# A change to a kernel

A Trainium2 kernel in raw Bass. Each change is traced through the code before it is run; then its result is given, and at the end why.

## The inputs

From the reference program:

~~~python
D_MODEL = 1024
BATCH = 1
SEQ = 1024
DEPTH = 1
N_MIXERS = 2
N_HGRN_LAYERS = (DEPTH + N_MIXERS - 1) // N_MIXERS
N_ATTN_LAYERS = (DEPTH - 1 + N_MIXERS - 1) // N_MIXERS
HGRN_HEAD_DIM = 128
HGRN_HEADS = D_MODEL // HGRN_HEAD_DIM
HGRN_CHUNK = 64
ATTN_HEADS = 16
ATTN_HEAD_DIM = D_MODEL // ATTN_HEADS
DILATED_GROUPS = ((128, 1), (512, 4), (2048, 16))
N_GROUPS = len(DILATED_GROUPS)
ATTN_BLOCK = 128
MLP_HIDDEN = 4 * D_MODEL
NORM_EPS = 1e-6
MIX_WIDTH = D_MODEL
CONV_WIDTH = MIX_WIDTH // 2
CONV_GROUPS = 8
CONV_K = 3
RET_WIDTH = MIX_WIDTH - CONV_WIDTH
RET_HEADS = 4
RET_HEAD_DIM = RET_WIDTH // RET_HEADS
RET_CHUNK = 128
ROPE_BASE = 10000.0
D_FF = 4 * D_MODEL
IN_COLS = 3 * CONV_WIDTH + 4 * RET_WIDTH
_drawn_inputs = setup_inputs
def setup_inputs(seed=0):
    out = dict(first_inputs(seed))
    for name, value in second_inputs(seed + 1).items():
        if name != "x":
            out[name + "_2"] = value
    return out
def setup_inputs(seed=0):
    import zlib
    import numpy as np
    out = dict(_drawn_inputs(seed))
    spreads = {}
    factors = {'hgrn_out_norm': 3.254, 'ret_norm_g_2': 3.215, 'norm_mlp': 2.721, 'conv_norm_g_2': 2.883}
    for name, (base, spread) in spreads.items():
        noise = np.random.default_rng([zlib.crc32(name.encode()), seed]).standard_normal(out[name].shape)
        drawn = base * np.exp(spread * noise) if base else spread * noise
        out[name] = __import__('jax').numpy.asarray(drawn.astype(out[name].dtype))
    for name, factor in factors.items():
        out[name] = (out[name] * factor).astype(out[name].dtype)
    return out
~~~

## The kernel

This version passes the check below. Parts that the changes do not touch are left out, as marked.

~~~python
from contextlib import ExitStack
import numpy as np
import concourse.bass as bass
from concourse import mybir
ALU = mybir.AluOpType
ACT = mybir.ActivationFunctionType
F32 = mybir.dt.float32
F32R = mybir.dt.float32r
U8 = mybir.dt.uint8
P = 128
D = 1024
S = 1024
KT = D // P
HALF = 512
NH = S // HALF
BLK = 128
NB = S // BLK
# ... lines 18 to 23 left out
HEADS1 = D // P
HEADS2 = 4
CONV_TILES = 4
# ... lines 27 to 36 left out
X_WINO = 4
B12 = 7
SWAPPED = (T2, T3, T4)
# ... lines 40 to 63 left out
T_NORM4 = T_NORM3 + 2
# ... lines 65 to 73 left out
        first = T_HGRN if n == 1 else T_HGRN2 + len(HG_ORDER) * (n - 2)
# ... lines 75 to 90 left out
    n, stride, first = step
# ... lines 92 to 97 left out
    n, stride, first = step
# ... lines 99 to 101 left out
def build(nc, stream, x_t, gains, conv_w, lower_bound, head_rows, head_scalars, rope, ident_in, ones_in, masks_in, x_park, op_park, out_t):
    with ExitStack() as ctx:
        cursor = [(nc.sbuf_base + 2047) // 2048 * 2048]
        def place(name, shape, dtype=F32, at=None):
            size = int(np.prod(shape[1:])) * (1 if dtype == U8 else 4)
# ... lines 107 to 114 left out
        def sem(name):
            return ctx.enter_context(nc.semaphore(name))
        KB = 1024
        at_x, at_r0, at_r1 = room(32 * KB), room(88 * KB), room(64 * KB)
        x_res = place("x_res", [P, KT, S], at=at_x)
# ... lines 120 to 130 left out
        sq_sum = place("sq_sum", [P, NH, HALF], at=at_sum)
# ... lines 132 to 134 left out
        work = place("work", [P, 4, HALF], at=at_work)
# ... lines 136 to 141 left out
        ident = place("ident", [P, P])
        ones = place("ones", [P, 3])
        gain = place("gain", [P, 9, KT])
        lb = place("lb", [P, 5, KT])
        cw = place("cw", [P, 3, CONV_TILES])
        tok_rms = place("tok_rms", [P, 2, NB, 2])
        G_MIX1, G_MLP1, G_MIX2, G_MLP2, G_FINAL, G_OUT1, G_OUT2, G_END1, G_END1_MIX2 = range(9)
# ... lines 149 to 153 left out
        def h_part(b, query, half=None):
# ... lines 155 to 190 left out
        for op, m, half in ((B11, 4, 0), (T1, 4, 1), (B21, 6, 0), (B22, 6, 1)):
# ... lines 192 to 223 left out
        prod_ps = ctx.enter_context(nc.psum_tensor("prod_ps", [P, 4, HALF], F32))
        side_ps = ctx.enter_context(nc.psum_tensor("side_ps", [P, 2, S], F32))
# ... lines 226 to 237 left out
        evac = sem("evac")
        side_done = sem("side_done")
# ... lines 240 to 244 left out
        x_landed = [[sem(f"x{half}_landed{k}") for k in range(KT)] for half in range(NH)]
# ... lines 246 to 249 left out
        x_parked = [sem(f"x_parked{n}") for n in range(len(SWAPPED))]
        x_back = [sem(f"x_back{n}") for n in range(len(SWAPPED))]
        op_parked = sem("op_parked")
        op_back = [sem(f"op_back{n}") for n in range(len(SWAPPED))]
# ... lines 254 to 274 left out
        sq_ready = sem("sq_ready")
        norm_sum = sem("norm_sum")
        var_ready = sem("var_ready")
        root_ready = sem("root_ready")
# ... lines 279 to 286 left out
        rms_widened = sem("rms_widened")
        states_ready = sem("states_ready")
        o_kept = sem("o_kept")
        o_normed = sem("o_normed")
        o_squared = sem("o_squared")
        v_t_ready = sem("v_t_ready")
# ... lines 293 to 298 stand in the diff
        banks = [prod_ps[:, n] for n in range(4)] + [side_ps[:, 0, 0:HALF], side_ps[:, 0, HALF:S]]
        inv_ps = side_ps[:, 1]
        near_banks = [banks[n] for n in (0, 1, 2, 3)]
        far_banks = [banks[n] for n in (4, 1, 5, 3)]
        bank_a, bank_b, bank_c = [banks[4], banks[2]], banks[5], banks[3]
        near_h = [stage[:, n] for n in range(4)]
        far_h = [op_raw[B21 + n // 2][:, n % 2] for n in range(4)]
        def plain_h(m):
            return [plain_raw[:, m + n % 2, (n // 2) * HALF:(n // 2 + 1) * HALF] for n in range(4)]
        Y_ORDER = SWAPPED + (T1,)
        PLAIN_ORDER = [piece for m in range(0, KT, 2) for piece in ((m, 0), (m + 1, 1), (m, 1), (m + 1, 0))]
        H_ORDER = (B11, T1, T2, B21, B22, T3, T4)
        def square_home(m, half):
            if m < X_WINO:
                return x_sq[:, half]
            if m < KT - 1:
                return x_raw[:, m + 1, half * HALF:(half + 1) * HALF]
            return stage[:, 0] if half else last_sq[:]
        early_product = side_ps[:, 0, HALF:S]
# ... lines 318 to 325 stand in the diff
            def load_unit(u, slot):
                sp.dma_start(w_raw[:, slot], stream[bass.ds(u, 1)].rearrange("u p k m -> (u p) k m")
                             ).then_inc(w_landed[slot], 16)
            def load_units(first, end):
                with sp.Fori(first // 2, end // 2) as i:
                    for slot in range(2):
                        sp.wait_ge(w_split, i * 2 + (slot - 1))
                        load_unit(i * 2 + slot, slot)
            def load_first(u, part):
                ks = slice(part * KT // 4, (part + 1) * KT // 4)
                sp.dma_start(w_raw[:, u, ks], stream[u, :, ks]).then_inc(first_landed[u][part], 16)
            def load_x(half, k):
                tok = slice(half * HALF, (half + 1) * HALF)
                sp.dma_start(x_in[:, k, tok], x_t[k, :, tok]).then_inc(x_landed[half][k], 16)
# ... lines 340 to 347 left out
            sp.dma_start(ones[:], ones_in).then_inc(tables_in, 16)
            sp.dma_start(ident[:], ident_in).then_inc(tables_in, 16)
            sp.dma_start(masks_f32[:], masks_in).then_inc(tables_in, 16)
            load_units(2, U_OUT1)
            sp.wait_ge(side_done, hgrn_step(HEADS1 + 1, "back") + 1)
            def load_next(u, slot):
                sp.wait_ge(w_split, u - 1)
# ... lines 355 to 357 left out
            def park_x(n):
                sp.dma_start(x_park[n], two(n)).then_inc(x_parked[n], 16)
            def fetch_x(n):
                sp.dma_start(two(n), x_park[n]).then_inc(x_back[n], 16)
            def mlp(u_before, u0, index):
                first_group, first_up = index * GROUPS[0], index * UP_PAIRS
                def park_new(n):
                    sp.wait_ge(evac, 2 * (u_before + 2 * n + 2))
                    park_x(n)
                def fetch_behind(g, r, u, n):
                    if n < 2:
                        sp.wait_ge(up_prod, at(g, 14, 7 * (first_up + r) + (3, 5)[n]))
                    else:
                        sp.wait_ge(prod, at(g, 16, 2 * (u0 + u) + 4))
                    fetch_x(n)
                def swap(g, n):
                    sp.wait_ge(down_taken, at(g, PAIR_PRODUCTS, first_group * PAIR_PRODUCTS + pair_index(n, "P4")))
                    park_x(n)
                def fetch_op(g, n):
                    sp.wait_ge(x_parked[n], at(g, 16, 16 * (index * PARKS[0] + 2)))
                    sp.dma_start(swapped[n][:].bitcast(F32), op_park[n].rearrange("p a (k t) -> p a k t", k=2)).then_inc(op_back[n], 16)
# ... lines 379 to 404 left out
                sp.wait_ge(y_ready, 4 * index + 4)
                for n in range(len(SWAPPED)):
                    sp.dma_start(op_park[n].rearrange("p a (k t) -> p a k t", k=2), swapped[n][:].bitcast(F32)).then_inc(op_parked, 16)
                sp.wait_ge(op_parked, 16 * len(SWAPPED) * (index + 1))
                groups, down = GROUPS[index], PLAIN_DOWN[index]
                with sp.Fori(0, groups - 1) as g:
# ... lines 411 to 414 left out
                for n in range(len(SWAPPED)):
# ... lines 416 to 418 left out
                        fetch_behind(groups, 3, 6, n)
            for k in range(KT):
                u = U_OUT1 + k
                sp.wait_ge(w_split, u - 1)
                load_unit(u, u % 2)
                sp.dma_start(x_res[:, k], x_t[k]).then_inc(x_again[k], 16)
# ... lines 425 to 436 stand in the diff
                pool.wait_ge(w_landed[slot], (u - slot) * 8 + 16)
                if slot_free is not None:
                    pool.wait_ge(*slot_free)
                elif not (isinstance(u, int) and u < 2):
                    pool.wait_ge(prod, u * 2 - 2)
# ... lines 442 to 444 left out
                for part in range(4):
                    ks = slice(part * KT // 4, (part + 1) * KT // 4)
                    low = nc.gpsimd.tensor_tensor(w_lo[:, slot, ks], w_raw[:, slot, ks],
                                                  w_hi[:, slot, ks].bitcast(F32), ALU.subtract)
                low.then_inc(w_split, 1)
            def split_after_late_start(u, slot, seen):
                pool.wait_ge(w_landed[slot], (u - slot) * 8 + 16)
                pool.wait_ge(tiles_used, seen)
                early, last = slice(0, KT - 1), slice(KT - 1, KT)
# ... lines 454 to 458 left out
                nc.gpsimd.tensor_copy(w_hi[:, slot, last], w_raw[:, slot, last]).then_inc(high_made, 1)
                pool.drain()
                nc.gpsimd.tensor_tensor(w_lo[:, slot, last], w_raw[:, slot, last],
                                        w_hi[:, slot, last].bitcast(F32), ALU.subtract).then_inc(w_split, 1)
            def split_third():
# ... lines 464 to 468 left out
                for part in range(4):
                    ks = slice(part * KT // 4, (part + 1) * KT // 4)
# ... lines 471 to 507 left out
            def split_both(u, q, s2_ahead=False):
# ... lines 509 to 516 left out
                for n in range(2):
                    for slot in range(2):
                        ks = slice(4 + 2 * n, 6 + 2 * n)
# ... lines 520 to 554 left out
            for u in range(2):
                for part in range(4):
                    ks = slice(part * KT // 4, (part + 1) * KT // 4)
                    pool.wait_ge(first_landed[u][part], 16)
                    high = nc.gpsimd.tensor_copy(w_hi[:, u, ks], w_raw[:, u, ks])
# ... lines 560 to 565 left out
                    low = nc.gpsimd.tensor_tensor(w_lo[:, u, ks], w_raw[:, u, ks], w_hi[:, u, ks].bitcast(F32),
# ... lines 567 to 571 left out
            split_after_late_start(U_OUT1 + 2, 0, 1)
            split_after_late_start(U_OUT1 + 3, 1, 2)
            split_units(U_OUT1 + 4, U_MLP1)
            split_mlp(U_MLP1, 0)
            split_units(U_MLP1 + PLAIN_DOWN[0] + 2, U_OUT2 + 2)
            split_after_late_start(U_OUT2 + 2, 0, 3)
# ... lines 578 to 583 stand in the diff
                if half == 0:
                    pe.wait_ge(w_split, u + 1)
                if not (isinstance(u, int) and u < 2):
                    pe.wait_ge(evac, u * 2 + (half - 3))
            def tiles(slot, half, region, ks, count=None, into=None):
                into = prod_ps[:, 2 * slot + half] if into is None else into
                act = slice(half * HALF, (half + 1) * HALF)
                for k in ks:
                    if count is not None:
                        pe.wait_ge(*count(k, half))
                    w_h, w_l = w_hi[:, slot, k], w_lo[:, slot, k]
                    a_h, a_l = hi[region][:, k, act], lo[region][:, k, act]
                    nc.tensor.matmul(into, w_h, a_h, start=(k == 0), stop=False)
                    nc.tensor.matmul(into, w_h, a_l, start=False, stop=False)
                    last = nc.tensor.matmul(into, w_l, a_h, start=False, stop=(k == KT - 1))
                return last
            def product(u, slot, half, region, count=None, mid=None):
                begin(u, slot, half)
                tiles(slot, half, region, range(KT // 2), count)
                if mid is not None:
                    mid()
                tiles(slot, half, region, range(KT // 2, KT), count).then_inc(prod, 1)
            def by_tile_then_half(ready, before):
                return lambda k, half: (ready, before + (2 * k + half + 1))
            def late_start(u, region, count, after):
                for b in range(4):
                    begin(u + b // 2, b // 2, b % 2)
                    last = tiles(b // 2, b % 2, region, range(KT - 1), count)
                    if b % 2:
                        last.then_inc(tiles_used, 1)
                    for step in after[b]:
                        step()
                for b in range(4):
                    tiles(b // 2, b % 2, region, [KT - 1], count).then_inc(prod, 1)
# ... lines 618 to 622 left out
            def pair_free(step):
                if not (isinstance(step, int) and step < 2):
                    pe.wait_ge(side_taken[step_pair(step)], earlier_uses(step))
                return step_pair(step)
            def taken_from(step):
                pe.wait_ge(side_taken[step_pair(step)], earlier_uses(step, 2))
            def all_taken(step):
# ... lines 630 to 632 left out
            def blocks_128(pair, lhs, rhs, n=NB):
                for c in range(n):
                    mm = nc.tensor.matmul(side_ps[:, pair, c * BLK:(c + 1) * BLK], lhs(c), rhs(c),
                                          start=True, stop=True)
                mm.then_inc(side_done, 1)
            def turn(pair, src):
                for c in range(NB):
                    mm = nc.tensor.transpose(side_ps[:, pair, c * BLK:(c + 1) * BLK], src(c), ident[:])
                mm.then_inc(side_done, 1)
            def block_of(x):
                return lambda c: x[:, c * BLK:(c + 1) * BLK]
            def outputs(pair, v, scores, state, q):
                for c in range(NB):
                    dst = side_ps[:, pair, c * BLK:(c + 1) * BLK]
                    mm = nc.tensor.matmul(dst, scores[:, c], v[:, c], start=True, stop=(c == 0))
                    if c > 0:
                        mm = nc.tensor.matmul(dst, q(c), state[:, c],
                                              start=False, stop=True)
                mm.then_inc(side_done, 1)
            def sums(pair, squares, groups=slice(0, 1), chunks=range(NB), finished=True):
                n = groups.stop - groups.start
                for c in chunks:
                    mm = nc.tensor.matmul(side_ps[:, pair, c * n:(c + 1) * n], squares[:, c * BLK:(c + 1) * BLK],
                                          ones[:, groups], start=True, stop=True)
                if finished:
                    mm.then_inc(side_done, 1)
            def spread(pair, which=0, wide=None, chunks=range(NB)):
                for c in chunks:
                    src = tok_rms[:, which, c, 0:1].to_broadcast([P, P]) if wide is None else wide[:, c]
                    mm = nc.tensor.transpose(side_ps[:, pair, c * BLK:(c + 1) * BLK], src, ident[:])
                mm.then_inc(side_done, 1)
            flat_sum = sq_sum[:].rearrange("p h t -> p (h t)")
            flat_sum_g = sq_sum_g[:].rearrange("p h t -> p (h t)")
            def norm_sums(t, count, total=flat_sum, chunks=range(NB)):
                all_taken(t)
                pe.wait_ge(norm_sum, count)
# ... lines 669 to 680 left out
            def hgrn_iteration(n, par, mid_start=False, i=None):
# ... lines 682 to 686 left out
                def level(number, h, b):
# ... lines 688 to 694 left out
                    size = (1 << number) // 2
                    for j in range(NB // 2):
# ... lines 697 to 699 left out
                        mm = nc.tensor.matmul(side_ps[:, pair, j * BLK:(j + 1) * BLK], h_mix[:, j], moving,
# ... lines 701 to 752 left out
            def tiles_as_split(u, count):
                for k in range(KT):
# ... lines 755 to 758 left out
                    last = tiles(u, 0, 0, [k], count)
# ... lines 760 to 762 left out
            tiles(0, 1, 0, range(KT), x_count).then_inc(prod, 1)
            tiles(1, 1, 0, range(KT)).then_inc(prod, 2)
# ... lines 765 to 770 left out
            tiles(0, 0, 0, range(KT - 2, KT), into=early_product).then_inc(prod, 1)
# ... lines 772 to 790 left out
            def wino(into, slot, which, operand, first):
                for kk in range(2):
                    w_h, w_l = weight(slot, which, kk)
                    a_h, a_l = operand[0][:, kk], operand[1][:, kk]
                    nc.tensor.matmul(into, w_h, a_h, start=first and kk == 0, stop=False, skip_group_check=not first)
                    nc.tensor.matmul(into, w_h, a_l, start=False, stop=False, skip_group_check=not first)
                    mm = nc.tensor.matmul(into, w_l, a_h, start=False, stop=kk == 1, skip_group_check=not first)
                return mm
# ... lines 799 to 823 stand in the diff
                        nc.tensor.matmul(into, w_h, a_h, start=k == 0, stop=False)
# ... lines 825 to 838 stand in the diff
                for n in (0, 2, 3):
                    piece(n, (0, 1), h_count)
                pe.wait_ge(evac, 2 * u - 2)
                piece(1, (0, 1), h_count)
                for n in range(4):
# ... lines 844 to 858 stand in the diff
                    pe.wait_ge(w_parts, at(g, 4 * GROUP_PAIRS, 4 * (first_pair + q) + part))
                def free(g, p, name):
                    pe.wait_ge(down_taken, at(g, PAIR_PRODUCTS, first_group * PAIR_PRODUCTS + pair_index(p, name)))
                def ready(g, op):
                    pe.wait_ge(s_ready, at(g, 7, 7 * first_group + H_ORDER.index(op) + 1))
                def first(g, p):
                    parts(g, 5 + p, 1)
                    if p == 0:
                        ready(g, B11)
                        pe.wait_ge(evac, at(g, 16, 2 * (u0 + 4)))
# ... lines 869 to 871 left out
                def fourth(g, p):
                    u = u0 + 6 + p
                    pe.wait_ge(w_split, at(g, 8, u + 1))
                    pe.wait_ge(evac, at(g, 16, 2 * u + 2))
# ... lines 876 to 910 left out
                def upper(into, i, half, first, start, mid=None):
                    act = slice(half * HALF, (half + 1) * HALF)
                    for kk in range(KT - X_WINO):
# ... lines 914 to 923 left out
                        mm = nc.tensor.matmul(into, w_l, a_h, start=False, stop=kk == KT - X_WINO - 1,
                                              skip_group_check=not first)
# ... lines 926 to 928 left out
                def first_up_pair(u, into, after_p3, after_p7):
# ... lines 930 to 932 left out
                    pe.wait_ge(evac, 2 * u - 2)
# ... lines 934 to 936 left out
                    pe.wait_ge(evac, 2 * u - 1)
# ... lines 938 to 957 left out
                def up_pair(g, r, q, u, into, both_split=True, new=False, behind_down=False, fetched=False, in_last=None):
# ... lines 959 to 989 left out
                    bank = b_u
                    both(S2, T2, False, 3, y_wait=1).then_inc(up_prod, 1)
                    bank = b_w
                    both(A12, B21, True, None).then_inc(up_prod, 1)
                    copied(g, r, 3)
                    bank = b_u
                    both(S3, T3, False, 4, y_wait=2).then_inc(up_prod, 1)
                    copied(g, r, 2)
                    bank = b_v
# ... lines 999 to 1068 left out
            def ret_iteration(n, par, first=False):
# ... lines 1070 to 1073 left out
                count = by_tile_then_half(u_ready, 48) if first else None
# ... lines 1075 to 1128 left out
            roots = HEADS1 + HEADS2 + CONV_TILES + 3
            mlp(U_MLP2, 1, 80, 2 * KT, T_NORM3, 5, roots + 1)
        @block.vector
        def _(dve):
            def tokens(half):
                return slice(half * HALF, (half + 1) * HALF)
            def bank(slot, half):
                return prod_ps[:, 2 * slot + half]
            def wait_prod(u, half):
                dve.wait_ge(prod, u * 2 + (half + 1))
            def done_step(step):
                dve.wait_ge(side_done, step_number(step) + 1)
                return side_ps[:, step_pair(step)]
            def taken(step):
                return side_taken[step_pair(step)]
            def factor(t, chunks=slice(0, NB)):
                nc.vector.tensor_scalar(one_norm[:, chunks], done_step(t)[:, chunks], 1.0 / D, EPS,
                                        ALU.mult, ALU.add).then_inc(taken(t), 1)
                dve.drain()
                nc.vector.reciprocal(one_norm[:, chunks], one_norm[:, chunks]).then_inc(var_ready, 1)
# ... lines 1149 to 1159 left out
            def add_squares(half, slot, total, count):
                dve.wait_ge(sq_ready, count)
                return nc.vector.tensor_tensor(total[:, half], total[:, half], work[:, slot], ALU.add)
# ... lines 1163 to 1431 left out
            def advance_to_mlp(u0, index, gain_row, high_before, sq_before, t_norm, reload=False):
# ... lines 1433 to 1484 left out
                for n, (op, other) in enumerate(((T2, T1), (T3, B12))):
                    dve.wait_ge(x_parked[n], 16 * (index * PARKS[0] + 1))
                    for kk in range(2):
                        part = nc.vector.scalar_tensor_tensor(
# ... lines 1489 to 1513 left out
                def take(g, p, name, m, half, src):
                    if name == "P1" and p < len(SWAPPED):
                        dve.wait_ge(x_back[p], at(g, 16, 16 * (index * PARKS[0] + 1)))
                    dve.wait_ge(down_prod, at(g, PAIR_PRODUCTS, first_group * PAIR_PRODUCTS + pair_index(p, name)))
                    nc.vector.tensor_tensor(x_res[:, m, tokens(half)], src, x_res[:, m, tokens(half)],
                                            ALU.add).then_inc(down_taken, 1)
# ... lines 1520 to 1556 left out
                def sums(g, u, slot, free=None):
                    if free is None:
                        free = prod, at(g, 16, 2 * (u0 + u) - 2)
                    weight_sums(at(g, 64, (u0 + u - slot) * 8 + 16), free, slot)
# ... lines 1561 to 1697 left out
            def rotated(dst, u, slot, half):
                tok = tokens(half)
# ... lines 1700 to 1712 left out
            def ret_states(n):
# ... lines 1714 to 1716 left out
                for c in range(1, NB - 1):
                    dve.drain()
                    last = nc.vector.scalar_tensor_tensor(
# ... lines 1720 to 1737 left out
            def ret_iteration(n, par, first=False):
# ... lines 1739 to 1774 left out
                turned = done_step(step).rearrange("p (c k) -> p c k", c=NB)
                for odd in range(2):
                    last = nc.vector.tensor_scalar(r_k_t[:, odd::2], turned[:, odd::2],
# ... lines 1778 to 1807 left out
            def conv_factor(j):
                t = T_CONV + 2 * j
                nc.vector.tensor_scalar(tok_rms[:, 0].rearrange("p c g -> p (c g)"),
                                        done_step(t)[:, 0:2 * NB], 1.0 / CONV_GROUP, EPS,
                                        ALU.mult, ALU.add).then_inc(taken(t), 1)
                dve.drain()
                nc.vector.reciprocal(tok_rms[:, 0], tok_rms[:, 0]).then_inc(var_ready, 1)
            def conv_widen(j):
                dve.wait_ge(root_ready, HEADS1 + HEADS2 + 4 + j)
# ... lines 1817 to 1819 left out
            def conv_y(j):
                t, tile = T_CONV + 2 * j + 1, HEADS2 + j
                nc.vector.scalar_tensor_tensor(o_keep[:], o_keep[:], gain[:, G_OUT2, tile:tile + 1],
                                               done_step(t), ALU.mult, ALU.mult).then_inc(taken(t), 1)
# ... lines 1824 to 1835 left out
            for j in range(CONV_TILES):
# ... lines 1837 to 1855 left out
                for tap in (1, 2):
                    dve.drain()
                    nc.vector.scalar_tensor_tensor(conv_t[:], conv_u[:, tap:tap + S], cw[:, tap, j:j + 1],
                                                   conv_t[:], ALU.mult, ALU.add)
                for half in range(NH):
# ... lines 1861 to 1866 left out
                dve.drain()
                dve.sem_inc(o_kept, 1)
            conv_factor(CONV_TILES - 1)
            conv_widen(CONV_TILES - 1)
            conv_y(CONV_TILES - 1)
            advance_to_mlp(U_OUT2, 1, G_MLP2, 80, 64, T_NORM3)
# ... lines 1873 to 1924 stand in the diff
            act.dma_start(gain[:, 0:8], gains).then_inc(gains_in, 16)
            act.dma_start(lb[:, 0], lower_bound).then_inc(params_in, 16)
            act.dma_start(cw[:], conv_w).then_inc(params_in, 16)
            act.dma_start(r_c1[:], head_scalars).then_inc(params_in, 16)
            def tokens(half):
                return slice(half * HALF, (half + 1) * HALF)
            act.wait_ge(warm, 1)
            nc.scalar.activation(sig[:, 1, 0:8], sig[:, 0, 0:8], ACT.Square)
            act.wait_ge(gains_in, 16)
            def high_part(src, m, half, gain_row):
                nc.scalar.activation(hi[0][:, m, tokens(half)], src[:, m, tokens(half)], ACT.Copy,
                                     scale=gain[:, gain_row, m:m + 1]).then_inc(u_high, 1)
            def first_square(n):
                if n >= 4:
                    act.wait_ge(sq_added, n - 3)
                nc.scalar.activation(work[:, n % 4], x_in[:, n % KT, tokens(n // KT)], ACT.Square).then_inc(sq_ready, 1)
# ... lines 1941 to 1951 left out
            def root(count, view):
                act.wait_ge(var_ready, count)
                nc.scalar.activation(view, view, ACT.Sqrt).then_inc(root_ready, 1)
            for half in range(NH):
                act.wait_ge(prod, half + 1)
                nc.scalar.activation(h_v_t[0][:, tokens(half)], prod_ps[:, half], ACT.Copy).then_inc(evac, 1)
            root(1, one_norm)
            act.wait_ge(side_done, T_NORM0 + 2)
            nc.scalar.activation(inv_rms[:, HALF:S], side_ps[:, 1, HALF:S], ACT.Copy).then_inc(half_spread, 1)
            def sigmoid_g(u0, h, half):
                act.wait_ge(evac, 2 * (u0 + h) + half + 1)
                nc.scalar.activation(sig[:, half], g_in[:, half], ACT.Sigmoid).then_inc(g_sig, 1)
            def high_y(h, half, y_before):
                act.wait_ge(y_full, y_before + 2 * h + half + 1)
                nc.scalar.activation(hi[1][:, h, tokens(half)], g_in[:, half], ACT.Copy).then_inc(u_high, 1)
            def squares_o(count):
                act.wait_ge(o_kept, count - HEADS1)
                nc.scalar.activation(o_sq[:], o_keep[:], ACT.Square).then_inc(o_squared, 1)
            def gather(b, head, number):
# ... lines 1971 to 1976 left out
                nc.scalar.activation(mix[:, :, :, 1], second[:, :, 1, :, 1], ACT.Copy).then_inc(level_mixed, 1)
            def done_step(step):
                act.wait_ge(side_done, step_number(step) + 1)
                return side_ps[:, step_pair(step)]
# ... lines 1981 to 1990 left out
            def take_o(n, i=None, par=0):
                step = hgrn_step(n, "o", i, par)
                o = done_step(step)
                nc.scalar.activation(o_sq[:], o, ACT.Square).then_inc(o_squared, 1)
                nc.scalar.activation(o_keep[:], o, ACT.Copy).then_inc(taken(step), 1)
            def take_back(n, i=None, par=0):
                step = hgrn_step(n, "back", i, par)
                o_at = ho[:, n - 2] if isinstance(n, int) else ho[:, bass.ds(n - 2, 1)].rearrange("p a s -> p (a s)")
                nc.scalar.activation(o_at, done_step(step), ACT.Copy).then_inc(taken(step), 1)
                act.drain()
                act.sem_inc(heads_back, 1)
            def hgrn_iteration(n, par, i=None):
# ... lines 2003 to 2008 left out
                def q_sigmoid(half):
                    act.wait_ge(evac, g + (half + 5))
# ... lines 2011 to 2092 left out
            def advance(u0, make_operand, gain_row, with_gain=False):
                for m in range(KT):
                    for half in range(NH):
# ... lines 2096 to 2101 left out
                        if with_gain:
                            nc.scalar.activation(work[:, slot + 1], x_res[:, m, tokens(half)], ACT.Square,
                                                 scale=gain[:, G_END1, m:m + 1]).then_inc(sq_ready, 1)
# ... lines 2105 to 2123 left out
            def advance_to_mlp(u0, index, gain_row):
# ... lines 2125 to 2129 left out
                def scale(m, half):
                    op = (B21, B22)[half] if m >= 2 else (B11, T3)[half]
                    nc.scalar.activation(xop_raw[op][:, m % 2], x_res[:, m, tokens(half)], ACT.Copy,
                                         scale=gain[:, gain_row, m:m + 1]).then_inc(x_scaled, 1)
# ... lines 2134 to 2159 left out
            def mlp(u0, index, count, finish):
# ... lines 2161 to 2204 left out
                def summed(g, q, n):
                    return at(g, 2 * GROUP_PAIRS, 2 * (first_pair + q) + n)
# ... lines 2207 to 2273 left out
                def scale_new():
                    row = (G_MLP1, G_MLP2)[index]
                    for op, m, half in ((B11, 4, 0), (B12, 4, 1), (B21, 6, 0)):
                        for kk in range(2):
                            part = nc.scalar.activation(y_raw[op][:, kk], x_res[:, m + kk, tokens(half)], ACT.Copy,
                                                        scale=gain[:, row, m + kk:m + kk + 1])
# ... lines 2280 to 2318 left out
                def plain_high(n, h):
                    m = n // 4 * 2
                    k, half = PLAIN_ORDER[n]
                    nc.scalar.activation(hi[1][:, k, tokens(half)], h[2 * half + k - m], ACT.Copy).then_inc(h_high, 1)
# ... lines 2323 to 2362 left out
            with act.Fori(0, HEADS2 - 1) as n:
                ret_head(n)
            for half in range(NH):
                sigmoid_g(U_G2, 0, half)
                high_y(0, half, 2 * HEADS1)
            squares_o(HEADS1 + HEADS2)
            sigmoid_g(U_G2, 1, 0)
            root(HEADS1 + HEADS2 + 3, one_norm)
# ... lines 2371 to 2373 left out
            for h in range(2, HEADS2):
                for half in range(NH):
                    sigmoid_g(U_G2, h, half)
                    high_y(h, half, 2 * HEADS1)
            for j in range(CONV_TILES):
                squares_o(HEADS1 + HEADS2 + 1 + j)
                root(HEADS1 + HEADS2 + 4 + j, tok_rms[:, 0])
                act.wait_ge(y_full, 2 * (HEADS1 + HEADS2 + 1 + j))
                nc.scalar.activation(hi[1][:, HEADS2 + j], o_keep[:], ACT.Copy).then_inc(u_high, 2)
# ... lines 2383 to 2394 stand in the diff
    later = ("P1", "P5", "P4 of last", "P6", "P2", "P3")
    if name == "P4":
        return len(first) + len(later) * p + 3 if p < PAIRS - 1 else PAIR_PRODUCTS
    return first.index(name) + 1 if p == 0 else len(first) + len(later) * (p - 1) + later.index(name) + 1
def level_masks():
    s, t = np.arange(BLK)[:, None], np.arange(BLK)[None, :]
    out = np.zeros((BLK, 2, LEVELS - 1, BLK), np.float32)
    for n in range(LEVELS - 1):
        h = 1 << n
        mask = (s // (2 * h) == t // (2 * h)) & (s % (2 * h) < h) & (t % (2 * h) >= h)
        out[:, 0, n], out[:, 1, n] = mask, mask.T
    return out
def retention_constants():
    scale = np.float32(P ** -0.5)
    idx = np.arange(BLK, dtype=np.float32)
    rows = np.zeros((P, HEADS2, 4 * BLK), np.float32)
    scalars = np.zeros((P, HEADS2, 3), np.float32)
    for h in range(HEADS2):
        log_gamma = np.log(np.float32(1.0) - np.float32(2.0) ** np.float32(-5.0 - h))
# ... lines 2414 to 2424 left out
    half = P // 2
# ... lines 2426 to 2433 left out
def kernel(**inputs):
# ... lines 2435 to 2479 left out
    ones = np.zeros((P, 3), np.float32)
    ones[:, 0] = 1.0
    for g in range(2):
        ones[g * CONV_GROUP:(g + 1) * CONV_GROUP, 1 + g] = 1.0
    arrays = {
        "stream": stream,
        "x_t": np.ascontiguousarray(a["x"][0][TOKEN_AT].T).reshape(KT, P, S),
        "gains": np.ascontiguousarray(gains),
        "conv_w": np.ascontiguousarray(a["conv_w_2"].reshape(3, CONV_TILES, P).transpose(2, 0, 1)),
        "lower_bound": np.ascontiguousarray(by_tile(a["hgrn_lower_bound"][0])),
# ... lines 2490 to 2492 left out
        "ident": np.eye(P, dtype=np.float32),
        "ones": ones,
        "masks": level_masks(),
    }
    nc = bacc.Bacc("TRN2", target_bir_lowering=False, num_devices=1, dynamic_dma_scratch_size=1024)
    args = [nc.dram_tensor(n, v.shape, mybir.dt.from_np(v.dtype), kind="ExternalInput").ap()
            for n, v in arrays.items()]
    out_t = nc.dram_tensor("out_t", (KT, P, S), F32, kind="ExternalOutput").ap()
# ... lines 2501 to 2507 stand in the diff
~~~

## The check

Each version is built for the chip and then run in the instruction-level simulator with its race detector on. The run must end, and the outputs must be finite and agree with the reference within bounds. A version can fail by a data race, a semaphore race, a deadlock, NaN or inf, wrong values, a read of memory that it has not written, or a refusal by the build. The simulator fills memory that was never written with NaN and refuses most reads of bytes that still belong to an earlier tile. The race detector takes semaphore waits and drains, with what follows from them, as order. Queue order serves between TensorE's matmuls and transposes, except in the row-tile case below; on another engine it does not order a compute instruction's write after an earlier compute instruction's read, whatever the distance. It also counts as data races, when nothing orders them, two engines on one PSUM bank and 32-partition quadrant, reads included; two matmuls from different row tiles of one tiling mode into one bank and quadrant; and two Pool instructions in which different Q7 cores both read or both write the same 16 partitions, the cores being counted from each operand's start partition. A wait on an engine's compute instruction covers its earlier compute instructions. Most reads of SBUF or PSUM bytes last written under another tensor's name are refused, padding included.

## Change 1, to the kernel above

~~~diff
--- before.py
+++ after.py
@@ -293,6 +293,11 @@
         y_full = sem("y_full")
         heads_back = sem("heads_back")
         final_tile = sem("final_tile")
+        gained = sem("gained")
+        rms_copied = sem("rms_copied")
+        last_turned = sem("last_turned")
+        chunk_final = sem("chunk_final")
+        pool_final = sem("pool_final")
         stored = sem("stored")
         lb_step = sem("lb_step")
         one_norm = tok_rms[:, 0, :, 0]
@@ -318,8 +323,28 @@
         WARM_PRODUCTS = 2
         def half_chunks(half):
             return range(half * NB // 2, (half + 1) * NB // 2)
-        LAST_ORDER = [(m, half) for m in range(KT - 4) for half in range(NH)]
-        LAST_ORDER += [(m, half) for half in range(NH) for m in range(KT - 4, KT)]
+        QUARTER = HALF // 2
+        LAST_TILES = 4
+        LAST_ORDER = [(m, half * HALF, HALF) for m in range(KT - LAST_TILES) for half in range(NH)]
+        LAST_ORDER += [(m, first, size) for first, size in ((0, HALF), (HALF, QUARTER), (HALF + QUARTER, QUARTER))
+                       for m in range(KT - LAST_TILES, KT)]
+        WHOLE_PIECES = 2 * (KT - LAST_TILES) + LAST_TILES
+        NORM_CHUNKS = [range(0, 4), range(4, 6), range(6, 8)]
+        NORM_TOKENS = [slice(0, HALF), slice(HALF, HALF + QUARTER), slice(HALF + QUARTER, S)]
+        def last_home(n):
+            m, first, size = LAST_ORDER[n]
+            if n < WHOLE_PIECES:
+                return prod_ps[:, 2 * (m % 2) + first // HALF]
+            home = (1, 3, 0, 2)[n % LAST_TILES]
+            return prod_ps[:, home, first - HALF:first - HALF + size]
+        def last_home_was(n):
+            if n < WHOLE_PIECES:
+                m, first, _ = LAST_ORDER[n]
+                return [p for p in range(n) if LAST_ORDER[p][0] % 2 == m % 2 and LAST_ORDER[p][1] == first][-1]
+            return WHOLE_PIECES - LAST_TILES + (None, None, 2, 3)[n - WHOLE_PIECES] \
+                if WHOLE_PIECES + 2 <= n < WHOLE_PIECES + LAST_TILES else 2 * (KT - LAST_TILES) - 1
+        TURNED_TILES = 4
+        turned_homes = [banks[5], banks[1]]
         block = ctx.enter_context(nc.Block())
         @block.sync
         def _(sp):
@@ -425,12 +450,29 @@
             mlp(U_OUT1, U_MLP1, 0)
             load_units(U_MLP1 + PLAIN_DOWN[0] + 2, U_MLP2)
             mlp(U_OUT2, U_MLP2, 1)
-            for half in range(NH):
-                for k in range(KT):
-                    tok = slice(half * HALF, (half + 1) * HALF)
-                    sp.wait_ge(final_tile, half * KT + k + 1)
-                    sp.dma_start(out_t[k, :, tok], x_res[:, k, tok]).then_inc(stored, 16)
-            sp.wait_ge(stored, 16 * NH * KT)
+            def store(k, part):
+                tok = NORM_TOKENS[part]
+                sp.dma_start(out_t[k, :, tok], x_res[:, k, tok]).then_inc(stored, 16)
+            def store_two(k, part):
+                tok, ks = NORM_TOKENS[part], slice(k, k + 2)
+                sp.dma_start(out_t[ks, :, tok].rearrange("k p t -> p k t"), x_res[:, ks, tok]).then_inc(stored, 16)
+            for n in range(KT // 2):
+                sp.wait_ge(final_tile, n + 1)
+                store(n, 0)
+                sp.wait_ge(pool_final, n + 1)
+                store(KT // 2 + n, 0)
+            for n in range(KT // 2):
+                sp.wait_ge(final_tile, KT // 2 + 2 * n + 2)
+                store_two(2 * n, 1)
+            sp.wait_ge(chunk_final, 1)
+            store_two(0, 2)
+            sp.wait_ge(final_tile, KT + KT // 2 + 2)
+            store_two(TURNED_TILES, 2)
+            sp.wait_ge(chunk_final, 2)
+            store_two(2, 2)
+            sp.wait_ge(final_tile, KT + KT)
+            store_two(TURNED_TILES + 2, 2)
+            sp.wait_ge(stored, 16 * (KT + KT // 2 + 4))
         @block.gpsimd
         def _(pool):
             def split_unit(u, slot, slot_free=None):
@@ -578,6 +620,10 @@
             split_after_late_start(U_OUT2 + 3, 1, 4)
             split_units(U_OUT2 + 4, U_MLP2)
             split_mlp(U_MLP2, 1)
+            pool.wait_ge(rms_copied, 1)
+            for m in range(KT // 2, KT):
+                nc.gpsimd.scalar_tensor_tensor(x_res[:, m, 0:HALF], x_res[:, m, 0:HALF], gain[:, G_FINAL, m:m + 1],
+                                               work[:, 1], ALU.mult, ALU.mult).then_inc(pool_final, 1)
         @block.tensor
         def _(pe):
             def begin(u, slot, half):
@@ -799,25 +845,44 @@
             x_op = list(zip(xop_hi, xop_lo))
             y_op = list(zip(y_hi, y_lo))
             h_op = list(zip(op_hi, op_lo))
-            def end_sums(half):
-                t = T_NORM4 + 2 * half
-                (pair_free if half else all_taken)(t)
-                pe.wait_ge(norm_sum, 6 + half)
-                sums(t % 2, flat_sum, chunks=half_chunks(half))
-            def end_spread(half):
-                t = T_NORM4 + 2 * half + 1
-                if half == 0:
+            def end_sums(part):
+                t = T_NORM4 + 2 * part
+                (pair_free if part else all_taken)(t)
+                pe.wait_ge(norm_sum, 6 + part)
+                sums(t % 2, flat_sum, chunks=NORM_CHUNKS[part])
+            def last_sums(squares, first, base):
+                for c in NORM_CHUNKS[2]:
+                    at_c = c * BLK - first
+                    mm = nc.tensor.matmul(side_ps[:, T_NORM4 % 2, c:c + 1],
+                                          squares[:, at_c:at_c + BLK], ones[:, 0:1],
+                                          start=base and c == NORM_CHUNKS[2][0], stop=not base, skip_group_check=True)
+                return mm
+            def end_base_sums():
+                pair_free(T_NORM4 + 4)
+                pe.wait_ge(norm_sum, 8)
+                last_sums(flat_sum, 0, True)
+            def end_last_sums():
+                pe.wait_ge(sq_ready, 80 + len(LAST_ORDER))
+                last_sums(work[:, 2 * (len(LAST_ORDER) % 2)], NORM_TOKENS[2].start, False).then_inc(side_done, 1)
+            def turn_chunk(n):
+                tok = slice(NORM_TOKENS[2].start + n * BLK, NORM_TOKENS[2].start + (n + 1) * BLK)
+                for m in range(TURNED_TILES):
+                    mm = nc.tensor.transpose(turned_homes[n][:, m * BLK:(m + 1) * BLK], x_res[:, m, tok], ident[:])
+                mm.then_inc(last_turned, 1)
+            def end_spread(part):
+                t = T_NORM4 + 2 * part + 1
+                if part == 0:
                     all_taken(t)
-                pe.wait_ge(root_ready, HEADS1 + HEADS2 + CONV_TILES + 5 + half)
-                spread(t % 2, chunks=half_chunks(half))
+                pe.wait_ge(root_ready, HEADS1 + HEADS2 + CONV_TILES + 5 + part)
+                spread(t % 2, chunks=NORM_CHUNKS[part])
             def last_down(u, h_count):
                 def piece(n, ks, count=None):
-                    m, half = LAST_ORDER[n]
-                    act = slice(half * HALF, (half + 1) * HALF)
-                    into = prod_ps[:, 2 * (m % 2) + half]
+                    m, first, size = LAST_ORDER[n]
+                    act = slice(first, first + size)
+                    into = last_home(n)
                     for k in ks:
                         if count is not None:
-                            pe.wait_ge(*count(k, half))
+                            pe.wait_ge(*count(k, first // HALF))
                         at_w = 4 * (m % 2) + k
                         w_h, w_l = w_hi[:, m // 2 % 2, at_w], w_lo[:, m // 2 % 2, at_w]
                         a_h, a_l = hi[1][:, k, act], lo[1][:, k, act]
@@ -825,14 +890,10 @@
                         nc.tensor.matmul(into, w_h, a_l, start=False, stop=False)
                         mm = nc.tensor.matmul(into, w_l, a_h, start=False, stop=k == WINO - 1)
                     return mm
-                def bank_of(n):
-                    m, half = LAST_ORDER[n]
-                    return m % 2, half
                 def whole(n):
-                    m, half = LAST_ORDER[n]
+                    m = LAST_ORDER[n][0]
                     pe.wait_ge(w_split, u + m // 2 + 1)
-                    ahead = [p for p in range(n) if bank_of(p) == bank_of(n)][-1]
-                    pe.wait_ge(evac, 2 * u + ahead + 1)
+                    pe.wait_ge(evac, 2 * u + last_home_was(n) + 1)
                     piece(n, range(WINO)).then_inc(prod, 1)
                 pe.wait_ge(w_split, u + 1)
                 pe.wait_ge(evac, 2 * u - 4)
@@ -844,15 +905,24 @@
                     piece(n, (2,), h_count)
                 for n in range(4):
                     piece(n, (3,), h_count).then_inc(prod, 1)
-                for n in range(4, 13):
+                first = WHOLE_PIECES
+                for n in range(4, first + 2):
                     whole(n)
                 end_sums(0)
-                whole(13)
+                whole(first + 2)
                 end_spread(0)
-                whole(14)
-                whole(15)
+                for n in range(first + 3, first + 6):
+                    whole(n)
                 end_sums(1)
+                whole(first + 6)
                 end_spread(1)
+                whole(first + 7)
+                end_base_sums()
+                pe.wait_ge(gained, TURNED_TILES)
+                turn_chunk(0)
+                end_last_sums()
+                turn_chunk(1)
+                end_spread(2)
             def mlp(u0, index, before, h_before, t_norm, count, roots):
                 first_group, first_up, first_pair = index * GROUPS[0], index * UP_PAIRS, index * MLP_PAIRS[0]
                 def parts(g, q, part):
@@ -1873,52 +1943,69 @@
             def last_advance(u0):
                 dve.drain()
                 nc.vector.memset(sq_sum[:], 0.0)
-                tokens_of = [slice(h * NB // 2, (h + 1) * NB // 2) for h in range(NH)]
+                all_sums = sq_sum[:].rearrange("p h t -> p (h t)")
                 def take(n):
-                    m, half = LAST_ORDER[n]
-                    if half == 0 and m % 2 == 0 and m < 2 * len(SWAPPED):
+                    m, first, size = LAST_ORDER[n]
+                    if first == 0 and m % 2 == 0 and m < 2 * len(SWAPPED):
                         dve.wait_ge(x_back[m // 2], 16 * sum(PARKS))
                     dve.wait_ge(prod, 2 * u0 + n + 1)
-                    nc.vector.tensor_tensor(x_res[:, m, tokens(half)], bank(m % 2, half),
-                                            x_res[:, m, tokens(half)], ALU.add).then_inc(evac, 1)
+                    nc.vector.tensor_tensor(x_res[:, m, first:first + size], last_home(n),
+                                            x_res[:, m, first:first + size], ALU.add).then_inc(evac, 1)
                 def add(n):
-                    if n and LAST_ORDER[n - 1][1] == LAST_ORDER[n][1]:
+                    _, first, size = LAST_ORDER[n]
+                    if n and LAST_ORDER[n - 1][1] == first:
                         dve.drain()
-                    add_squares(LAST_ORDER[n][1], 2 * ((n + 1) % 2), sq_sum, 81 + n)
-                def half_summed():
+                    dve.wait_ge(sq_ready, 81 + n)
+                    total = all_sums[:, first:first + size]
+                    nc.vector.tensor_tensor(total, total, work[:, 2 * ((n + 1) % 2), 0:size], ALU.add)
+                def summed():
                     dve.drain()
                     dve.sem_inc(norm_sum, 1)
-                def finals(half, tiles):
-                    t = T_NORM4 + 2 * half + 1
-                    rms = done_step(t)[:, tokens(half)]
+                def finals(part, tiles):
+                    rms = done_step(T_NORM4 + 2 * part + 1)[:, NORM_TOKENS[part]]
                     for m in tiles:
-                        nc.vector.scalar_tensor_tensor(
-                            x_res[:, m, tokens(half)], x_res[:, m, tokens(half)], gain[:, G_FINAL, m:m + 1],
-                            rms, ALU.mult, ALU.mult).then_inc(final_tile, 1)
-                first_half = 2 * KT - 4
-                for n in range(first_half):
+                        x = x_res[:, m, NORM_TOKENS[part]]
+                        nc.vector.scalar_tensor_tensor(x, x, gain[:, G_FINAL, m:m + 1], rms, ALU.mult, ALU.mult
+                                                       ).then_inc(final_tile, 1)
+                def variance(part):
+                    chunks = NORM_CHUNKS[part]
+                    factor(T_NORM4 + 2 * part, slice(chunks.start, chunks.stop))
+                first = WHOLE_PIECES
+                for n in range(first):
                     take(n)
                     if n:
                         add(n - 1)
-                add(first_half - 1)
-                half_summed()
-                take(first_half)
-                factor(T_NORM4, tokens_of[0])
-                add(first_half)
-                take(first_half + 1)
-                add(first_half + 1)
-                finals(0, range(0, 2))
-                take(first_half + 2)
+                add(first - 1)
+                summed()
+                take(first)
+                add(first)
+                take(first + 1)
+                add(first + 1)
+                variance(0)
+                take(first + 2)
+                add(first + 2)
+                finals(0, range(0, 1))
+                take(first + 3)
+                finals(0, range(1, 2))
+                add(first + 3)
+                summed()
                 finals(0, range(2, 3))
-                add(first_half + 2)
-                take(first_half + 3)
+                take(first + 4)
+                add(first + 4)
                 finals(0, range(3, 4))
-                add(first_half + 3)
-                half_summed()
-                finals(0, range(4, 6))
-                factor(T_NORM4 + 2, tokens_of[1])
-                finals(0, range(6, KT))
-                finals(1, range(KT))
+                take(first + 5)
+                variance(1)
+                add(first + 5)
+                take(first + 6)
+                finals(1, range(0, 1))
+                add(first + 6)
+                summed()
+                finals(1, range(1, 3))
+                take(first + 7)
+                finals(1, range(3, 5))
+                variance(2)
+                finals(1, range(5, KT))
+                finals(2, range(TURNED_TILES, KT))
             mlp(U_MLP2, 1, 2 * KT, T_NORM3, last_advance)
         @block.scalar
         def _(act):
@@ -2383,12 +2470,37 @@
             advance_to_mlp(U_OUT2, 1, G_MLP2)
             roots = HEADS1 + HEADS2 + CONV_TILES + 3
             def last_squares(u0):
-                for n, (m, half) in enumerate(LAST_ORDER):
+                def last_root(part):
+                    chunks = NORM_CHUNKS[part]
+                    root(roots + 2 + part, one_norm[:, chunks.start:chunks.stop])
+                def square(n):
+                    m, first, size = LAST_ORDER[n]
                     act.wait_ge(evac, 2 * u0 + n + 1)
-                    nc.scalar.activation(work[:, 2 * ((n + 1) % 2)], x_res[:, m, tokens(half)], ACT.Square
-                                         ).then_inc(sq_ready, 1)
-                    if m == KT - 1:
-                        root(roots + 2 + half, one_norm[:, half * NB // 2:(half + 1) * NB // 2])
+                    nc.scalar.activation(work[:, 2 * ((n + 1) % 2), 0:size], x_res[:, m, first:first + size],
+                                         ACT.Square).then_inc(sq_ready, 1)
+                    if first == HALF and size == HALF:
+                        x = x_res[:, m, NORM_TOKENS[2]]
+                        nc.scalar.activation(x, x, ACT.Copy, scale=gain[:, G_FINAL, m:m + 1]).then_inc(gained, 1)
+                first = WHOLE_PIECES
+                for n in range(first + 2):
+                    square(n)
+                last_root(0)
+                square(first + 2)
+                act.wait_ge(side_done, T_NORM4 + 2)
+                nc.scalar.activation(work[:, 1], side_ps[:, (T_NORM4 + 1) % 2, 0:HALF], ACT.Copy).then_inc(rms_copied, 1)
+                for n in range(first + 3, first + 6):
+                    square(n)
+                last_root(1)
+                for n in range(first + 6, first + 8):
+                    square(n)
+                last_root(2)
+                act.wait_ge(last_turned, 2)
+                act.drain()
+                for c in range(2):
+                    tok = NORM_TOKENS[2]
+                    nc.scalar.activation(x_res[:, 2 * c:2 * c + 2, tok],
+                                         turned_homes[c].rearrange("p (k t) -> p k t", k=2), ACT.Copy,
+                                         scale=tok_rms[:, 0, NORM_CHUNKS[2].start + c, 0:1]).then_inc(chunk_final, 1)
             mlp(U_MLP2, 1, roots + 1, last_squares)
 def pair_index(p, name):
     first = ("P1", "P5", "P6", "P2", "P3")
@@ -2501,7 +2613,11 @@
     parks = [nc.dram_tensor(name, (len(SWAPPED), P, 2, S), F32).ap() for name in ("x_park", "op_park")]
     build(nc, *args, *parks, out_t)
     got = run_bass_kernel_spmd(nc, [arrays], core_ids=[0]).results[0]["out_t"]
-    by_place = np.ascontiguousarray(np.asarray(got).reshape(D, S).T)
+    got = np.array(got).reshape(KT, P, S)
+    last, chunks, tiles = 3 * S // 4, 2, 4
+    turned = got[:tiles, :, last:].reshape(chunks, 2, P, tiles // 2, BLK)
+    got[:tiles, :, last:] = turned.transpose(1, 3, 4, 0, 2).reshape(tiles, P, S - last)
+    by_place = np.ascontiguousarray(got.reshape(D, S).T)
     out = np.empty_like(by_place)
     out[TOKEN_AT] = by_place
     return out.reshape(1, S, D)
~~~

### Trace

1. The diff, hunk by hunk:
- New semaphores `gained`, `rms_copied`, `last_turned`, `chunk_final`, `pool_final`.
- `LAST_ORDER` becomes 20 pieces. n=0..7 are m 0..3 by half. n=8..11 are m 4..7 at tokens 0:512, n=12..15 at 512:768, n=16..19 at 768:1024. New names: `last_home`, `last_home_was`, `NORM_CHUNKS`, `NORM_TOKENS`, `turned_homes` (banks 5 and 1).
- sync: stores are split by part, 16 increments each.
- gpsimd: four `scalar_tensor_tensor` on `x_res[:, 4:8, 0:512]` reading `work[:, 1]`.
- tensor: three sum/spread rounds, a split last sum, and transposes of x tiles 0..3.
- vector: `last_advance` reordered.
- scalar: in-place gain copies, a PSUM copy of rms into `work[:, 1]`, and final copies from the turned banks.
- host: un-turns the last quarter of tiles 0..3.

2. Product homes. Does a new product overwrite a bank still being read? n=12 goes to bank 1 and waits evac for index 7, which covers n=5 (m=2, half 1). n=13 takes bank 3, covered the same way by n=7. n=14 takes bank 0 after index 10 (m=6), and n=15 takes bank 2 after index 11. These hold.

3. n=16 shares bank 1 with n=12, yet `last_home_was(16)` is 7. Could PE write while DVE performs `take(12)`? `end_spread(0)` precedes it and waits root_ready from `last_root(0)`. That waits var_ready from `variance(0)`, issued after `take(first + 1)`, so takes 12 and 13 are done. n=18 (bank 0) follows `end_sums(1)`, whose norm_sum 7 comes after `take(15)`. n=19 (bank 2) follows it too. Closed by those waits.

4. Turned banks. `turned_homes[1]` is bank 1, last read by `take(16)`. `end_base_sums` waits norm_sum 8, whose `summed()` follows `take(18)`. Bank 5 is `side_ps[:, 0, HALF:S]`, a different bank from the pair-0 sums at the low columns. The transposes wait `gained` 4. They do not race with the takes.

5. Last sum. `end_last_sums` waits sq_ready 80+20. Square 19 writes slot 2*(20%2)=0, and the PE reads `work[:, 2 * (20 % 2)]`, slot 0. The base matmul for c=6 has start=True and clears the bank's bits, c=7 then overwrites, and the later two accumulate. Columns 6 and 7 receive tiles 0..6 from sq_sum plus tile 7. Values are right.

6. Store counts. Part 0 makes 8 stores, part 1 makes 4, part 2 makes 4, so 16. The wait is 16*(8+4+4)=256. `final_tile` reaches 4+8+4=16, and the last wait is KT+KT=16. `chunk_final` reaches 2, `pool_final` 4. No hang there.

7. Host layout. ACT reads turned bank c as p (k t) with k=2 into tiles 2c and 2c+1. The source columns m*128.. hold tile m, token on the partition. Stored row 2c+k, partition p, column t holds tile 2k+t//128, feature t%128, token 128c+p. Reshape (2, 2, P, 2, BLK) transposed (1,3,4,0,2) gives tile, feature, chunk, token. This matches.

8. The ACT read of spread 0. After `square(first + 2)` ACT waits side_done T_NORM4+2 and runs Copy from `side_ps[:, (T_NORM4 + 1) % 2, 0:HALF]`. On DVE, `finals(0, range(0, 1))` follows `add(first + 2)` and waits on the same spread through `done_step(T_NORM4 + 1)`, then reads `[:, 0:512]` of the same pair: the same bank, all quadrants. Does anything order the two reads? DVE never waits `rms_copied`, and `add(14)` waits only sq_ready 95, which square 14 raised before the copy. ACT does not wait `final_tile`. `add(15)` later waits sq_ready 96, raised after the copy, so tiles 2 and 3 are ordered, but tiles 0 and 1 are not. Both engines are released by one spread. The Trainium skill's PSUM page states that ScalarE-read with VectorE-read on one bank and quadrant collides, and the check counts reads. This is a bank conflict.

9. The third spread. `end_spread(2)` writes chunks 6 and 7, columns 768:1024 of the spread pair, in the same 2 KiB bank as columns 512:768. It waits only root_ready of `last_root(2)`, which needs var_ready of `variance(2)`. DVE issues `finals(1, range(5, KT))` after `variance(2)`, still reading `NORM_TOKENS[1]` in that bank. `end_spread` takes no free wait unless part is 0. So the transposes can write the bank while DVE reads it for tiles 5..7. This is a second unordered pair. Spread 1 against `finals(0)` does not have this problem, since those are different banks.

10. The in-place gain. For n=1, 3, 5, 7 ACT runs Square reading `x_res[:, m, 512:1024]`, then immediately Copy writing `x_res[:, m, 768:1024]`, with no wait or drain between them. The check's rule says queue order on ACT does not order a write after an earlier read. The Square's sq_ready increment is not waited on by ACT. This is another unordered pair, met at n=1, before the others.

11. Pool. `work[:, 1]` is written by ACT before `rms_copied`, and the last squares use slots 0 and 2 only. x tiles 4..7 at 0:512 were squared by n=11, before that copy, and taken by DVE earlier. All operands are in SBUF and start at partition 0. The Trainium skill does not say whether this instruction form is accepted on GpSimd, so a small refusal risk stays.

12. Weighing: the arithmetic, counts and host layout agree, so neither a hang nor wrong values is expected first. Three unordered pairs stand on every schedule: the ACT write after read at n=1, the ACT/DVE reads of the spread bank, and the PE write beside `finals(1, 5..7)`. The forecast is a data race, first at the in-place gain copy, with the PSUM bank conflicts behind it.

Verdict before the run: it fails with a data race (chance of passing: 7 in 100).

### Result

The version was refused by the build.

~~~text
ValueError: I-1943: Engine Pool is invalid for TensorScalarPtr instruction. Must be DVE. A scalar_tensor_tensor runs only on the Vector engine (DVE), and the compiler refuses the program. Use nc.vector.scalar_tensor_tensor
  line 2614, in kernel: build(nc, *args, *parks, out_t)
  line 476, in build: @block.gpsimd
  line 625, in _: nc.gpsimd.scalar_tensor_tensor(x_res[:, m, 0:HALF], x_res[:, m, 0:HALF], gain[:, G_FINAL, m:m + 1],
~~~

## Trying a fix

The build stops at line 625, before any run: I-1943 says that `nc.gpsimd.scalar_tensor_tensor` becomes a TensorScalarPtr instruction, which Pool may not issue. Change 1 put that call in the Pool block, to scale tiles 4 to 7 by `gain` and by the rms in `work[:, 1]`. Step 11 left the form open. No other printed line uses it on Pool. A repair needs two products in a form Pool accepts. `tensor_tensor`, already used there, serves with `gain` broadcast; a wait or an explicit drain must separate the products, since the second reads the first's output. Moving the call to DVE would undo the split. The pairs of steps 8, 9 and 10 also stand: they need a wait on `rms_copied`, a wait on `final_tile` and a drain.

~~~diff
--- before.py
+++ after.py
@@ -623,6 +623,9 @@
             pool.wait_ge(rms_copied, 1)
             for m in range(KT // 2, KT):
-                nc.gpsimd.scalar_tensor_tensor(x_res[:, m, 0:HALF], x_res[:, m, 0:HALF], gain[:, G_FINAL, m:m + 1],
-                                               work[:, 1], ALU.mult, ALU.mult).then_inc(pool_final, 1)
+                x = x_res[:, m, 0:HALF]
+                nc.gpsimd.tensor_tensor(x, x, work[:, 1], ALU.mult)
+                pool.drain()
+                nc.gpsimd.tensor_tensor(x, x, gain[:, G_FINAL, m:m + 1].to_broadcast([P, HALF]),
+                                        ALU.mult).then_inc(pool_final, 1)
         @block.tensor
         def _(pe):
@@ -923,4 +926,5 @@
                 end_last_sums()
                 turn_chunk(1)
+                pe.wait_ge(final_tile, KT // 2 + KT)
                 end_spread(2)
             def mlp(u0, index, before, h_before, t_norm, count, roots):
@@ -1985,4 +1989,5 @@
                 take(first + 2)
                 add(first + 2)
+                dve.wait_ge(rms_copied, 1)
                 finals(0, range(0, 1))
                 take(first + 3)
@@ -2481,4 +2486,5 @@
                     if first == HALF and size == HALF:
                         x = x_res[:, m, NORM_TOKENS[2]]
+                        act.drain()
                         nc.scalar.activation(x, x, ACT.Copy, scale=gain[:, G_FINAL, m:m + 1]).then_inc(gained, 1)
                 first = WHOLE_PIECES
~~~

Pool now issues only `tensor_tensor`, so I-1943 should go. The new waits close no cycle: `rms_copied` needs `take(first + 2)` and spread 0, both ahead of DVE's wait, and `final_tile` reaches 4 + 8 = 12 from spread 1 alone. The drain orders Square before the in-place Copy. The remaining risk is the broadcast operand on Pool, or a left-out line that uses slot 1 of `work` or bank 5. A pass is likely. Chance of passing: 77 in 100.

The patched version passed the check.

The run confirms that the Pool accepts both `tensor_tensor` products, the broadcast gain included; the patched version was not run on a chip. The patch cures the refusal. The two waits and the `act.drain()` were not tested singly; they give up the overlap of spread 2 with `finals(1, range(5, KT))` and of ACT's rms copy with DVE's read. The forecast's "from spread 1 alone" is false: four of the twelve come from spread 0.

## Why change 1 failed

The rule comes from the message: a `scalar_tensor_tensor`, which combines a tensor with a scalar and the result with a second tensor in one instruction, runs on the Vector engine alone. Operand placement, waits and counts play no part in the refusal. Before the change both halves of the final scaling ran on `nc.vector` inside `finals`, and the printed Pool arithmetic was `tensor_copy` and `tensor_tensor`.

On a chip. The build refuses this version, so no program exists and nothing reaches a chip.

The trace in hindsight. Step 11 reached the right line but left it as "a small refusal risk". The printed kernel gave a warning: every `scalar_tensor_tensor` printed with its engine before the change is on `nc.vector`. A new pair of engine and instruction should have weighed more. Step 12 then ranked races first, although a build refusal is met before any race can be detected.

The three pairs of steps 8, 9 and 10 were never reached in the failing version. The patched version orders all three and passes, which does not show that each pair would have been reported alone. Step 4 took the sums to be in pair 0, which rests on the parity of `T_NORM4`, whose value is not printed.

To carry over. When a change moves work to another engine, check first that this engine accepts that exact instruction: `scalar_tensor_tensor` is Vector only, while the plain `tensor_tensor` subtracts and products of this kernel, with their operands in SBUF, build on the Pool. Rank such a refusal ahead of races, since the build comes before the race detector.
